# A change to a kernel

A Trainium2 kernel in raw Bass. Each change is traced through the code before it is run; then its result is given, and at the end why.

## The inputs

From the reference program:

~~~python
D_MODEL = 1024
BATCH = 1
SEQ = 512
DEPTH = 2
DEC_BATCH = 8
DEC_SEQ = 1
PAST_LEN = 256
PAGE_SIZE = 128
H_A = 4
DK_A = 128
DV_A = 128
RET_CHUNK = 128
ROPE_BASE = 10000.0
H_B = 4
DH_B = 64
DV_B = 2 * DH_B
Q_BLOCK = 128
N_BUCKETS = 32
MAX_DISTANCE = 128
H_C = 8
DH_C = 64
R_DECAY = 64
R_A = 64
R_V = 32
R_G = 160
LNX_EPS = 64e-5
W_AQ = H_A * DK_A
W_A = H_A * DV_A
W_BQK = H_B * 2 * DH_B
W_B = H_B * DV_B
W_C = H_C * DH_C
D_FF = 4 * D_MODEL
RET_COLS = 2 * W_AQ + 2 * W_A
DIFF_COLS = 2 * W_BQK + W_B
RWKV_COLS = 3 * W_C + R_DECAY + R_A + R_G
GATE_COLS = 3 * D_MODEL
IN_COLS = RET_COLS + DIFF_COLS + RWKV_COLS + GATE_COLS
EPS = 1e-6
kernel_name = 'hybrid_retention_diffattn_rwkv7_decoder_step'
~~~

The reference program's inputs, by name, type and shape:

~~~text
x_prompt: float32 [1, 512, 1024]
x_sample: float32 [8, 1, 1024]
c_prompt: float32 [1, 1024]
c_sample: float32 [8, 1024]
cache_k_diff: float32 [2, 20, 128, 4, 128]
cache_v_diff: float32 [2, 20, 128, 4, 128]
page_table: int32 [8, 2]
state_ret: float32 [2, 8, 4, 128, 128]
state_rwkv: float32 [2, 8, 8, 64, 64]
state_shift: float32 [2, 8, 1, 1824]
rel_bias: float32 [32, 4]
w_ada: float32 [2, 1024, 6144]
b_ada: float32 [2, 6144]
norm1: float32 [2, 1024]
norm2: float32 [2, 1024]
w_in: float32 [2, 1024, 8480]
qk_norm_q: float32 [2, 64]
qk_norm_k: float32 [2, 64]
lambda_q1: float32 [2, 64]
lambda_k1: float32 [2, 64]
lambda_q2: float32 [2, 64]
lambda_k2: float32 [2, 64]
subln_diff: float32 [2, 128]
mu_shift: float32 [2, 1824]
w0: float32 [2, 512]
w_decay_up: float32 [2, 64, 512]
a0: float32 [2, 512]
w_a_up: float32 [2, 64, 512]
w_g_up: float32 [2, 160, 512]
v0: float32 [1, 512]
w_v_down: float32 [1, 512, 32]
w_v_up: float32 [1, 32, 512]
k_k: float32 [2, 512]
k_a: float32 [2, 512]
r_k: float32 [2, 8, 64]
lnx_g: float32 [2, 512]
lnx_b: float32 [2, 512]
w_up_a: float32 [2, 512, 1024]
w_up_b: float32 [2, 512, 1024]
w_up_c: float32 [2, 512, 1024]
w_out: float32 [2, 1024, 1024]
w_ff1: float32 [2, 1024, 4096]
w_ff2: float32 [2, 4096, 1024]
~~~

## The kernel

This version passes the check below. Parts that the changes do not touch are left out, as marked.

~~~python
import math
from contextlib import ExitStack
import numpy as np
import concourse.bass as bass
from concourse import mybir
F32 = mybir.dt.float32
F32R = mybir.dt.float32r
I32 = mybir.dt.int32
ALU = mybir.AluOpType
ACT = mybir.ActivationFunctionType
AX = mybir.AxisListType
P = 128
# ... lines 13 to 15 left out
MT = SEQ // P
DEC = 8
T = SEQ + DEC
TH = T // 2
# ... lines 20 to 23 left out
HA, DA = 4, 128
HB, DB, DVB = 4, 64, 128
# ... lines 26 to 63 left out
def shape_constants():
# ... lines 65 to 83 left out
    before = same & (i[:, None] < i[None, :])
# ... lines 85 to 100 left out
    sc = DA ** -0.5
# ... lines 102 to 125 left out
    bb, hh, cc = r // 8, (r // 2) % 4, r % 2
# ... lines 127 to 136 left out
class Count:
    def __init__(self, sem):
        self.sem, self.base, self.i, self.per, self.j = sem, 0, None, 0, 0
    def next(self, by=1):
        self.j += by
        if self.i is None:
            self.base, self.j = self.base + self.j, 0
            return self.base
        return self.i * self.per + (self.base + self.j)
    def skip(self, n):
        assert self.i is None
        self.base += n
    def enter(self, i, per):
        self.i, self.per = i, per
    def leave(self, n):
        assert self.j == self.per, (self.j, self.per)
        self.base, self.i, self.j = self.base + n * self.per, None, 0
# ... lines 154 to 160 left out
def build(nc, a, consts, outs):
# ... lines 162 to 165 left out
    V, S, G, PE = nc.vector, nc.scalar, nc.gpsimd, nc.tensor
    with ExitStack() as ctx:
# ... lines 168 to 195 left out
        arena = sb("arena", AR)[:, :]
# ... lines 197 to 207 left out
        pb = [ctx.enter_context(nc.psum_tensor(f"pb{i}", [P, 512], F32))[:, :] for i in range(8)]
        def at(base, off, *dims):
            n = 1
            for d in dims:
                n *= d
            ap = base[:, off:off + n]
            if len(dims) == 2:
                return ap.rearrange("p (a b) -> p a b", a=dims[0])
            if len(dims) == 3:
                return ap.rearrange("p (a b c) -> p a b c", a=dims[0], b=dims[1])
            if len(dims) == 4:
                return ap.rearrange("p (a b c d) -> p a b c d", a=dims[0], b=dims[1], c=dims[2])
            return ap
        def C(name, *dims):
            return at(cst, COL[name][0], *(dims or (COL[name][1],)))
# ... lines 223 to 226 left out
        ident, ones, blk = C("ident"), C("ones"), C("blk")
        eps = small[:, 0:1]
        eps_ln = small[:, 1:2]
        lam = small[:, 2:3]
        def sem(name):
            return ctx.enter_context(nc.semaphore(name))
        sems = {n: sem(n) for n in (
            "split_high", "split_ready", "split_free", "y_split", "slot0_full", "slot1_full", "slot2_full", "slot3_full", "slot0_free", "slot1_free", "slot2_free", "slot3_free", "loaded", "states_loaded", "stored",
# ... lines 235 to 241 stand in the diff
        split_high, split_ready, split_free = sems["split_high"], sems["split_ready"], sems["split_free"]
        y_split_ready = sems["y_split"]
        loaded, stored = sems["loaded"], sems["stored"]
        states_loaded = sems["states_loaded"]
        dve_for_sp = sems["dve_for_sp"]
        page_full, page_free = [sems["page0_full"], sems["page1_full"]], sems["page_free"]
        scores_ready, scores_read, logits_ready = sems["scores_ready"], sems["scores_read"], sems["logits_ready"]
        exp_ready, weights_ready = sems["exp_ready"], sems["weights_ready"]
        turned, turned_read = sems["turned"], sems["turned_read"]
        values_ready, values_read = sems["values_ready"], sems["values_read"]
        slot_full = [sems[f"slot{n}_full"] for n in range(4)]
        slot_free = [sems[f"slot{n}_free"] for n in range(4)]
        def counts():
            c = {
                "split_high": Count(split_high), "split_ready": Count(split_ready), "split_free": Count(split_free),
                "pe_full": [Count(s) for s in slot_full], "sp_free": [Count(s) for s in slot_free],
                "dve_from_pe": Count(pe_for_dve), "pe_from_dve": Count(dve_for_pe),
                "act_from_pe": Count(pe_for_act), "pe_from_act": Count(act_for_pe),
                "act_from_dve": Count(dve_for_act), "dve_from_act": Count(act_for_dve),
                "dve": Chain(V, sems["dve_done"]), "act": Chain(S, sems["act_done"]),
                "loaded": Count(loaded), "stored": Count(stored),
                "sp_from_dve": Count(dve_for_sp),
            }
            return c
        def clear():
            with nc.Block() as block:
                @block.gpsimd
                def _(g):
                    for s in sems.values():
                        g.sem_clear(s)
        def mm(out, lhsT, rhs, start=True, stop=True):
            return PE.matmul(out, lhsT, rhs, start=start, stop=stop, skip_group_check=True)
        def tr(out, in_):
            return PE.transpose(out, in_, ident[0:in_.shape[0], 0:in_.shape[0]])
        def bc(ap, shape, *dims):
            for d in dims:
                ap = ap.unsqueeze(d)
            return ap.broadcast_to(shape)
        mult, add, sub, amax = ALU.mult, ALU.add, ALU.subtract, ALU.max
# ... lines 281 to 313 left out
        c["loaded"].skip(9 * 16)
        with nc.Block() as block:
# ... lines 316 to 320 left out
            def _(pe):
                for k in range(KD):
                    if k >= 4:
                        pe.wait_ge(dve_for_pe, c["pe_from_dve"].next())
# ... lines 325 to 327 left out
                pe.wait_ge(dve_for_pe, c["pe_from_dve"].next(5))
# ... lines 329 to 331 left out
                pe.wait_ge(dve_for_pe, c["pe_from_dve"].next())
# ... lines 333 to 340 left out
            def _(v):
                dv = c["dve"]
                for k in range(KD):
                    v.wait_ge(pe_for_dve, c["dve_from_pe"].next())
# ... lines 345 to 350 left out
                v.wait_ge(pe_for_dve, c["dve_from_pe"].next())
                dv(V.tensor_copy(csT.rearrange("p k s -> p (k s)"), pb[0][:, 0:72]))
                V.sem_inc(dve_for_pe, 1)
                v.wait_ge(pe_for_dve, c["dve_from_pe"].next())
# ... lines 355 to 358 left out
                V.sem_inc(dve_for_sp, 1)
            @block.sync
            def _(sp):
                sp.wait_ge(dve_for_sp, c["sp_from_dve"].next())
# ... lines 363 to 366 left out
        with nc.Fori(0, DEPTH) as l:
# ... lines 368 to 376 left out
            def load_w(sp, slot, src, k=8):
                sp.wait_ge(slot_free[slot], c["sp_free"][slot].next())
                n = src.shape[1]
                sp.dma_start(at(ring[slot], 0, k, 4096 // k)[:, :, 0:n],
                             src.rearrange("(k p) n -> p k n", p=P)).then_inc(slot_full[slot], 16)
            def load_w4(sp, slot, src):
                sp.wait_ge(slot_free[slot], c["sp_free"][slot].next())
                sp.dma_start(at(ring[slot], 0, 4, 512), src.rearrange("(k p) n -> p k n", p=P)).then_inc(slot_full[slot], 16)
# ... lines 385 to 419 left out
            with nc.Block() as block:
                @block.sync
                def _(sp):
                    n = 0
                    for name in PROW:
                        r0, nr = PROW[name]
                        if name == "v0":
                            src = a["v0"].rearrange("o (r c) -> (o r) c", c=P)
                        elif name == "mu":
                            mu = L("mu_shift")
                            sp.dma_start(arena[r0 + 14:r0 + 15, 0:32], mu[14 * P:RW].rearrange("(o c) -> o c", o=1)).then_inc(loaded, 16)
                            src = mu[0:14 * P].rearrange("(r c) -> r c", c=P)
                            n += 1
                        elif name == "r_k":
                            src = L("r_k").rearrange("(r h) d -> r (h d)", h=2)
                        else:
                            src = L(name).rearrange("(r c) -> r c", c=P)
                        sp.dma_start(arena[r0:r0 + src.shape[0], 0:P], src).then_inc(loaded, 16)
# ... lines 438 to 450 left out
            with nc.Block() as block:
# ... lines 452 to 455 left out
                def _(v):
                    dv = c["dve"]
                    v.wait_ge(pe_for_dve, c["dve_from_pe"].next())
# ... lines 459 to 477 left out
            with nc.Block() as block:
# ... lines 479 to 491 left out
                def _(pe):
                    for i in range(3):
                        for s in range(5):
# ... lines 495 to 500 left out
                            if s:
                                pe.wait_ge(dve_for_pe, c["pe_from_dve"].next())
# ... lines 503 to 506 left out
                def _(v):
                    with v.Fori(0, 3) as i:
                        c["dve_from_pe"].enter(i, 8)
                        c["dve"].enter(i, 8)
                        for s in range(5):
                            if s < 4:
                                v.wait_ge(pe_for_dve, c["dve_from_pe"].next())
# ... lines 514 to 516 left out
                            if s:
                                v.wait_ge(pe_for_dve, c["dve_from_pe"].next())
# ... lines 519 to 524 left out
            def norm_stage(gain, shift0, scale0, spill):
                with nc.Block() as block:
                    ht = at(arena, 4160, KD, T)
                    @block.vector
                    def _(v):
# ... lines 530 to 535 left out
                        dv(V.tensor_scalar(coef, modT[:, scale0:scale0 + KD, :], 1.0, None, add))
                        dv(V.tensor_tensor(coef, coef, bc(PR(gain), [P, KD, 9], 2), mult))
                        v.wait_ge(act_for_dve, c["dve_from_act"].next())
                        dv(V.reciprocal(rstd, rstd))
                        for part in range(2):
                            ks = slice(4 * part, 4 * part + 4)
                            dv(V.tensor_tensor(ht[:, ks], xT[:, ks], bc(rstd, [P, 4, T], 1), mult))
                            for k in range(4 * part, 4 * part + 4):
                                V.tensor_scalar(ht[:, k, 0:SEQ], ht[:, k, 0:SEQ], coef[:, k, 0:1],
                                                modT[:, shift0 + k, 0:1], mult, add)
                            dv(V.tensor_tensor(ht[:, ks, SEQ:T], ht[:, ks, SEQ:T], coef[:, ks, 1:9], mult))
                            dv(V.tensor_tensor(ht[:, ks, SEQ:T], ht[:, ks, SEQ:T],
                                               modT[:, shift0 + 4 * part:shift0 + 4 * part + 4, 1:9], add))
                            V.sem_inc(dve_for_act, 1)
                        for part in range(2):
                            ks = slice(4 * part, 4 * part + 4)
# ... lines 552 to 554 left out
                    def _(pe):
                        sq = at(arena, 0, KD, T)
                        for k in range(KD):
                            if k % 4 == 0:
                                pe.wait_ge(dve_for_pe, c["pe_from_dve"].next())
# ... lines 560 to 564 left out
                    def _(s):
# ... lines 566 to 570 left out
                        for part in range(2):
                            ks = slice(4 * part, 4 * part + 4)
# ... lines 573 to 575 left out
                    if spill:
                        @block.sync
                        def _(sp):
                            sp.dma_start(x_spill, x_raw).then_inc(stored, 16)
                            sp.wait_ge(stored, c["stored"].next(16))
            norm_stage("norm1", 0, 8, True)
            def token_major(col0, n_blocks):
                with nc.Block() as block:
# ... lines 584 to 588 left out
                    def _(pe):
                        for n in range(2 * n_blocks):
# ... lines 591 to 593 left out
                            for m in range(5):
                                if u == 0:
                                    pe.wait_ge(act_for_pe, c["pe_from_act"].next())
                                for k in range(4):
                                    tk = slice((4 * u + k) * T + m * P, (4 * u + k) * T + (m + 1) * P)
                                    for x, (h, w) in enumerate(((0, wh), (1, wh), (0, wl))):
# ... lines 600 to 605 left out
                        c["pe_from_act"].skip(5)
# ... lines 607 to 618 left out
                                c["act"](S.activation(arena[0:r, (b * 5 + m) * 512:(b * 5 + m + 1) * 512],
                                                      pb[m][0:r, :], ACT.Copy))
                                S.sem_inc(act_for_pe, 1)
                            if b + 1 < n_blocks:
                                split_hi(s, w_split, 2 * b + 3, (b + 1) % 2, 1, first=False)
                    @block.vector
                    def _(v):
                        for n in range(2 * n_blocks):
# ... lines 627 to 646 stand in the diff
            rot = [at(arena, 10240, 5, 512), at(arena, 12800, 5, 512)]
            qkT = at(arena, 0, 8, T)
            with nc.Block() as block:
                pe_part, dve_part = heads_to_columns(None, rot, qkT)
# ... lines 651 to 657 stand in the diff
                @block.vector
                def _(v):
                    dv = c["dve"]
                    tmp = at(arena, 15360, 5, HA, 64)
                    for n, (cn, sn) in enumerate((("cosq", "sinq"), ("cosk", "sink"))):
                        x = at(arena, n * 2560, 20, 2, 64).rearrange("p (m h) t d -> p m h t d", m=5)
                        o = at(arena, 10240 + n * 2560, 20, 2, 64).rearrange("p (m h) t d -> p m h t d", m=5)
                        cs = bc(C(cn, 5, 64), [P, 5, HA, 64], 2)
                        sn_ = bc(C(sn, 5, 64), [P, 5, HA, 64], 2)
                        x1, x2, o1, o2 = x[:, :, :, 0, :], x[:, :, :, 1, :], o[:, :, :, 0, :], o[:, :, :, 1, :]
                        dv(V.tensor_tensor(o1, x1, cs, mult))
                        dv(V.tensor_tensor(tmp, x2, sn_, mult))
                        dv(V.tensor_tensor(o1, o1, tmp, sub))
                        dv(V.tensor_tensor(o2, x1, sn_, mult))
                        dv(V.tensor_tensor(tmp, x2, cs, mult))
                        dv(V.tensor_tensor(o2, o2, tmp, add))
                    dve_part(v)
                    kt = at(arena, 12800, MT, HA, P)
                    dv(V.tensor_tensor(kt, kt, bc(C("tail"), [P, MT, HA, P], 1, 3), mult))
# ... lines 677 to 705 stand in the diff
                    dv(V.tensor_copy(od, at(pb[0], 0, HA, DEC)))
                    V.sem_inc(dve_for_pe, 1)
                    v.wait_ge(pe_for_dve, c["dve_from_pe"].next())
                    dv(V.tensor_copy(oa[0:DEC, MT, :], pb[1][0:DEC, :]))
                @block.tensor
# ... lines 711 to 737 stand in the diff
                                   qkT[:, h, SEQ + b:SEQ + b + 1])
                    t.then_inc(pe_for_dve, 1)
                    pe.wait_ge(dve_for_pe, c["pe_from_dve"].next())
                    for h in range(HA):
                        t = tr(pb[1][0:DEC, h * P:(h + 1) * P], od[:, h, :])
                    t.then_inc(pe_for_dve, 1)
                @block.sync
                def _(sp):
                    sr = L("state_ret").rearrange("b h d e -> d b h e")
                    so = Lo(ret_s).rearrange("b h d e -> d b h e")
                    for b in range(DEC):
# ... lines 749 to 758 stand in the diff
                dv(V.tensor_reduce(ms, sq.rearrange("p m (g d) -> p (m g) d", d=width), AX.X, add))
                V.sem_inc(dve_for_act, 1)
                v.wait_ge(act_for_dve, c["dve_from_act"].next())
                dv(V.reciprocal(ms, ms))
                og = o.rearrange("p m (g d) -> p (m g) d", d=width)
                dv(V.tensor_tensor(og, og, bc(ms, [P, groups, width], 2), mult))
            def act_root(s, ms, width):
                s.wait_ge(dve_for_act, c["act_from_dve"].next())
                c["act"](S.activation(ms, ms, ACT.Sqrt, bias=eps, scale=1.0 / width))
                S.sem_inc(act_for_dve, 1)
            with nc.Block() as block:
                oa = at(x_raw, 0, 5, 512)
                sg = at(arena, 10240, 5, 512)
                sq = at(arena, 12800, 5, 512)
                ms = small[:, 160:180]
                pe_part, dve_part = heads_to_columns(None, [oa], yT)
# ... lines 775 to 780 stand in the diff
                    act_root(s, ms, DA)
                @block.vector
                def _(v):
                    dv = c["dve"]
                    head_rms(v, dv, oa, sq, ms, 20, DA)
                    dv(V.tensor_tensor(sg, sg, Z(3), mult))
                    dv(V.tensor_tensor(oa, oa, sg, mult))
                    dve_part(v)
                @block.tensor
# ... lines 790 to 792 left out
            zq, zk, zv = Z(0), Z(1), Z(2)
            qkT2 = at(arena, 10240, 8, T)
            biasT = at(arena, 14912, HB, SEQ)
            with nc.Block() as block:
                sq = at(arena, 7680, 5, 512)
                ms = [small[:, 160:200], small[:, 200:240]]
                pe_part, dve_part = heads_to_columns(None, [zq, zk], qkT2)
                @block.vector
                def _(v):
                    dv = c["dve"]
                    dv(V.tensor_scalar(BR("qn"), BR("qn"), DB ** -0.5, None, mult))
                    for n, (z, g) in enumerate(((zq, "qn"), (zk, "kn"))):
                        head_rms(v, dv, z, sq, ms[n], 40, DB)
                        zg = z.rearrange("p m (g d) -> p (m g) d", d=DB)
                        dv(V.tensor_tensor(zg, zg, bc(BR(g), [P, 40, DB], 1), mult))
                    V.sem_inc(dve_for_sp, 1)
# ... lines 809 to 817 left out
                def _(sp):
# ... lines 819 to 821 left out
                    sp.wait_ge(dve_for_sp, c["sp_from_dve"].next())
                    for z, op, os in ((zk, k_p, k_s), (zv, v_p, v_s)):
                        sp.dma_start(Lo(op).rearrange("o (m p) h d -> p (o m) (h d)", p=P), z[:, 0:MT, :]).then_inc(stored, 16)
                        sp.dma_start(Lo(os).rearrange("b o h d -> b (o h d)"), z[0:DEC, MT, :]).then_inc(stored, 16)
                    sp.wait_ge(stored, c["stored"].next(64))
            ob = at(arena, 0, 5, 512)
            with nc.Block() as block:
# ... lines 829 to 832 left out
                units = [(h, qb) for h in range(HB) for qb in range(MT)]
                NU = len(units)
# ... lines 835 to 837 left out
                def _(v):
                    dv = c["dve"]
                    for n in range(NU + 1):
                        if n < NU:
                            h, qb = units[n]
                            kw = (qb + 1) * P
# ... lines 844 to 847 left out
                            for cc in range(2):
                                V.tensor_tensor(sn[:, cc, 0:kw], pb[2 * (n % 2) + cc][:, 0:kw], biasT[:, h, SEQ - kw:SEQ],
                                                add).then_inc(scores_read, 1)
                            v.wait_ge(scores_read, 2 * (n + 1))
                            dv(V.tensor_reduce(t8[:, 0:2], sn[:, :, 0:kw], AX.X, amax))
                            V.tensor_scalar(t8[:, 2:4], t8[:, 0:2], -1.0, None, mult).then_inc(logits_ready, 1)
                        if n:
                            h, qb = units[n - 1]
                            kw = (qb + 1) * P
# ... lines 857 to 860 left out
                            dv(V.tensor_scalar(pn[:, 1, 0:kw], pn[:, 1, 0:kw], t8[:, 7:8], None, mult))
                            if n >= 3:
                                v.wait_ge(turned, n - 2)
                            V.scalar_tensor_tensor(aw[(n - 1) % 2][:, 0:kw], pn[:, 0, 0:kw], t8[:, 6:7], pn[:, 1, 0:kw],
# ... lines 865 to 867 left out
                def _(s):
                    for n in range(NU + 2):
                        if n < NU:
                            kw = (units[n][1] + 1) * P
# ... lines 872 to 874 left out
                            for cc in range(2):
                                t = S.activation(p_[:, n % 2, cc, 0:kw], s_[:, n % 2, cc, 0:kw], ACT.Exp,
                                                 bias=st8(n)[:, 2 + cc:3 + cc], accum_out=st8(n)[:, 4 + cc:5 + cc])
                            t.then_inc(exp_ready, 1)
                        if 1 <= n <= NU:
                            qb = units[n - 1][1]
                            s.wait_ge(turned, n)
                            if n >= 3:
                                s.wait_ge(values_ready, n - 2)
                            S.activation(aT[(n - 1) % 2][:, 0:qb + 1, :], at(pb[4 + (n - 1) % 2], 0, MT, P)[:, 0:qb + 1, :],
                                         ACT.Copy).then_inc(turned_read, 1)
                        if n >= 2:
                            h, qb = units[n - 2]
                            s.wait_ge(values_ready, n - 1)
                            S.activation(ob[:, qb, h * P:(h + 1) * P], pb[6 + n % 2][:, 0:P], ACT.Copy)\
# ... lines 890 to 904 stand in the diff
                            pe.wait_ge(weights_ready, n)
                            if n >= 3:
                                pe.wait_ge(turned_read, n - 2)
                            for kb in range(qb + 1):
                                t = tr(pb[4 + (n - 1) % 2][:, kb * P:(kb + 1) * P], aw[(n - 1) % 2][:, kb * P:(kb + 1) * P])
                            t.then_inc(turned, 1)
                        if n >= 2:
                            h, qb = units[n - 2]
                            pe.wait_ge(turned_read, n - 1)
                            if n >= 4:
                                pe.wait_ge(values_read, n - 3)
                            for kb in range(qb + 1):
                                t = mm(pb[6 + n % 2][:, 0:P], aT[n % 2][:, kb, :], zv[:, kb, h * P:(h + 1) * P],
                                       start=(kb == 0), stop=(kb == qb))
                            t.then_inc(values_ready, 1)
            with nc.Block() as block:
# ... lines 921 to 934 left out
                def _(sp):
                    n = 0
                    for src in (a["cache_k_diff"], a["cache_v_diff"]):
                        for b in range(DEC):
                            if n >= 2:
                                sp.wait_ge(page_free, n - 1)
                            for g in range(NPG):
                                pid = sp.value_load(pages[0:1, b * NPG + g:b * NPG + g + 1], min_val=0,
                                                    max_val=a["cache_k_diff"].shape[1] - 1)
                                sp.dma_start(pg[b % 2][:, g, :], src[bass.ds(l, 1), bass.ds(pid, 1)]
# ... lines 945 to 947 left out
                def _(v):
# ... lines 949 to 951 left out
                    for b in range(DEC):
                        v.wait_ge(pe_for_dve, c["dve_from_pe"].next())
                        v.wait_ge(page_full[b % 2], 32 * (b // 2 + 1))
                        dv(V.tensor_tensor(prod, pg[b % 2], bc(pb[b % 2], [P, NPG, 512], 1), mult))
                        dv(V.tensor_reduce(scr[:, :, b, :], prod.rearrange("p g (x d) -> p g x d", d=DB), AX.X, add))
                        V.sem_inc(page_free, 1)
                        V.sem_inc(dve_for_pe, 1)
                    for g in range(NPG):
                        sg_ = scr[:, g].rearrange("p b (h c) -> p b h c", c=2)
                        dv(V.tensor_tensor(sg_, sg_, bc(biasD[:, g, :], [P, DEC, HB, 2], 1, 3), add))
                    dv(V.tensor_tensor(prod[0:DEC, 0, :], zqd[0:DEC, :], zk[0:DEC, MT, :], mult))
                    dv(V.tensor_reduce(own, prod[0:DEC, 0, :].rearrange("p (x d) -> p x d", d=DB), AX.X, add))
                    ow = own.rearrange("p (h c) -> p h c", c=2)
                    dv(V.tensor_tensor(ow, ow, bc(bias0[0:DEC], [DEC, HB, 2], 2), add))
                    dv(V.tensor_tensor(sown[0:DEC], bc(own, [DEC, DEC, 8], 1), bc(ident[0:DEC, 0:DEC], [DEC, DEC, 8], 2), mult))
                    V.sem_inc(dve_for_pe, 1)
                    v.wait_ge(pe_for_dve, c["dve_from_pe"].next())
# ... lines 969 to 975 left out
                    dv(V.tensor_scalar(comb[0:64], C("c1")[0:64], lam[0:64], None, mult))
                    dv(V.tensor_tensor(comb[0:64], C("c0")[0:64], comb[0:64], sub))
                    dv(V.tensor_scalar(comb2[0:64], comb[0:64], srow[0:64, PAST:PAST + 1], None, mult))
                    V.sem_inc(dve_for_pe, 1)
                    v.wait_ge(pe_for_dve, c["dve_from_pe"].next())
# ... lines 981 to 983 left out
                    for b in range(DEC):
                        v.wait_ge(pe_for_dve, c["dve_from_pe"].next())
# ... lines 986 to 988 left out
                    v.wait_ge(pe_for_dve, c["dve_from_pe"].next())
# ... lines 990 to 997 left out
                def _(pe):
                    pe.wait_ge(dve_for_pe, c["pe_from_dve"].next())
                    for b in range(DEC):
                        if b >= 2:
                            pe.wait_ge(dve_for_pe, c["pe_from_dve"].next())
                        mm(pb[b % 2], ident[0:DEC, b:b + 1].broadcast_to([DEC, P]), zqd[0:DEC, :]).then_inc(pe_for_dve, 1)
                    pe.wait_ge(dve_for_pe, c["pe_from_dve"].next(3))
# ... lines 1005 to 1008 left out
                    pe.wait_ge(dve_for_pe, c["pe_from_dve"].next())
                    for g in range(NPG):
                        mm(pb[1][:, g * 32:(g + 1) * 32], srow[0:64, g * P:(g + 1) * P], comb[0:64])
                    mm(pb[1][0:DEC, 64:96], C("selb")[0:64], comb2[0:64]).then_inc(pe_for_dve, 1)
                    pe.wait_ge(dve_for_pe, c["pe_from_dve"].next())
# ... lines 1014 to 1023 left out
                    pe.wait_ge(dve_for_pe, c["pe_from_dve"].next())
# ... lines 1025 to 1105 left out
            with nc.Block() as block:
                @block.sync
                def _(sp):
# ... lines 1109 to 1121 left out
                    sp.wait_ge(dve_for_sp, c["sp_from_dve"].next())
                    sp.dma_start(Lo(shift_p).rearrange("b o c -> b (o c)"), last_rows[0:1, 0:RW]).then_inc(stored, 16)
                    sp.dma_start(Lo(shift_s).rearrange("b o c -> b (o c)"), last_rows[1:9, 0:RW]).then_inc(stored, 16)
                    sp.wait_ge(dve_for_sp, c["sp_from_dve"].next())
                    sp.dma_start(v_spill, arena[:, 15600:15600 + HP * T]).then_inc(stored, 16)
                    sp.wait_ge(stored, c["stored"].next(48))
                @block.tensor
                def _(pe):
                    credit = c["pe_from_act"]
                    pe.wait_ge(loaded, c["loaded"].base + 128)
# ... lines 1132 to 1149 left out
                    pe.wait_ge(dve_for_pe, c["pe_from_dve"].next())
# ... lines 1151 to 1155 left out
                    pe.wait_ge(dve_for_pe, c["pe_from_dve"].next())
# ... lines 1157 to 1165 left out
                    pe.wait_ge(dve_for_pe, c["pe_from_dve"].next())
# ... lines 1167 to 1172 left out
                    pe.wait_ge(dve_for_pe, c["pe_from_dve"].next())
# ... lines 1174 to 1178 left out
                def _(s):
                    ac = c["act"]
                    def tiles(dst, fn, name=None):
                        for ct in range(HP):
                            s.wait_ge(pe_for_act, c["act_from_pe"].next())
                            for half in range(2):
                                hs = slice(half * TH, (half + 1) * TH)
# ... lines 1186 to 1218 left out
                def _(v):
# ... lines 1220 to 1229 left out
                    v.wait_ge(pe_for_dve, c["dve_from_pe"].next())
# ... lines 1231 to 1238 left out
                    V.sem_inc(dve_for_sp, 1)
# ... lines 1240 to 1254 left out
                    v.wait_ge(loaded, c["loaded"].base + 128)
                    dv(V.tensor_tensor(y3, y3, v_, sub))
                    dv(V.scalar_tensor_tensor(vkeep, y3, vm, v_, mult, add))
                    V.sem_inc(dve_for_sp, 1)
# ... lines 1259 to 1291 left out
                    v.wait_ge(pe_for_dve, c["dve_from_pe"].next())
# ... lines 1293 to 1300 left out
                    v.wait_ge(pe_for_dve, c["dve_from_pe"].next())
# ... lines 1302 to 1312 left out
            with nc.Block() as block:
# ... lines 1314 to 1318 left out
                def _(sp):
                    so = Lo(rwkv_s).rearrange("b (q g) i j -> g i b q j", g=2)
                    sp.wait_ge(dve_for_sp, c["sp_from_dve"].next())
                    for g in range(2):
                        for b in range(DEC):
                            sp.dma_start(so[g, :, b], ds_[g * 64:(g + 1) * 64, b]).then_inc(stored, 16)
                @block.tensor
                def _(pe):
                    def turn_tile(n):
                        src, first, dst = turns[n]
# ... lines 1329 to 1334 left out
                    for b in range(DEC):
                        if b >= 2:
                            pe.wait_ge(dve_for_pe, c["pe_from_dve"].next())
# ... lines 1338 to 1347 left out
                    pe.wait_ge(dve_for_pe, c["pe_from_dve"].next(3))
# ... lines 1349 to 1367 left out
                def _(v):
# ... lines 1369 to 1371 left out
                    for b in range(DEC):
# ... lines 1373 to 1376 left out
                        v.wait_ge(pe_for_dve, c["dve_from_pe"].next())
# ... lines 1378 to 1389 left out
                    V.sem_inc(dve_for_sp, 1)
                    v.wait_ge(pe_for_dve, c["dve_from_pe"].next())
# ... lines 1392 to 1401 left out
            with nc.Block() as block:
                @block.tensor
                def _(pe):
                    turn = c["pe_from_dve"]
                    for m in range(MT):
                        tok = slice(m * P, (m + 1) * P)
# ... lines 1408 to 1417 left out
                        for lv in range(6):
# ... lines 1419 to 1424 left out
                            for g in range(2):
                                pe.wait_ge(dve_for_pe, turn.next())
                                for hp in range(HP):
                                    hs = slice(hp * P, (hp + 1) * P)
# ... lines 1429 to 1432 left out
                        for cc in range(2):
# ... lines 1434 to 1447 left out
                            for hp in range(HP):
                                hs = slice(hp * P, (hp + 1) * P)
# ... lines 1450 to 1466 left out
                def _(v):
                    dv = c["dve"]
                    done = c["dve_from_pe"]
                    v.wait_ge(stored, states_stored)
# ... lines 1471 to 1508 left out
                    V.sem_inc(dve_for_sp, 1)
# ... lines 1510 to 1517 left out
                def _(sp):
                    sp.wait_ge(dve_for_sp, c["sp_from_dve"].next())
                    o = Lo(rwkv_p).rearrange("o (q g) i j -> g i (o q) j", g=2)
                    for g in range(2):
                        sp.dma_start(o[g], at(arena, 7264, HP, P)[g * 64:(g + 1) * 64, :, g * 64:(g + 1) * 64]).then_inc(stored, 16)
                    sp.wait_ge(stored, c["stored"].next(32))
            with nc.Block() as block:
# ... lines 1525 to 1545 left out
                def _(v):
# ... lines 1547 to 1563 left out
                    v.wait_ge(pe_for_dve, c["dve_from_pe"].next())
# ... lines 1565 to 1572 left out
            with nc.Block() as block:
# ... lines 1574 to 1615 left out
                def _(v):
# ... lines 1617 to 1626 left out
                    for q in range(6):
# ... lines 1628 to 1631 left out
                        for ct in range(4):
# ... lines 1633 to 1636 left out
                            v.wait_ge(pe_for_dve, c["dve_from_pe"].next())
                            for half in range(2):
                                hs = slice(half * TH, (half + 1) * TH)
# ... lines 1640 to 1657 left out
            with nc.Block() as block:
# ... lines 1659 to 1664 left out
                def _(pe):
                    for n in range(4):
                        if n < 2:
                            pe.wait_ge(dve_for_pe, c["pe_from_dve"].next())
# ... lines 1669 to 1683 left out
                def _(v):
# ... lines 1685 to 1693 left out
                    for b in range(2):
                        for ct in range(4):
                            v.wait_ge(pe_for_dve, c["dve_from_pe"].next())
# ... lines 1697 to 1752 left out
            with nc.Block() as block:
# ... lines 1754 to 1778 left out
                def _(v):
# ... lines 1780 to 1782 left out
                    for og in range(2):
                        for ct in range(4):
                            v.wait_ge(pe_for_dve, c["dve_from_pe"].next())
# ... lines 1786 to 1793 left out
        with nc.Block() as block:
            @block.tensor
            def _(pe):
                for m in range(5):
                    if m >= 3:
                        pe.wait_ge(dve_for_pe, c["pe_from_dve"].next())
# ... lines 1800 to 1804 left out
            def _(v):
                for m in range(5):
                    r = P if m < MT else DEC
                    v.wait_ge(pe_for_dve, c["dve_from_pe"].next())
# ... lines 1809 to 1811 left out
                    V.sem_inc(dve_for_sp, 1)
            @block.sync
            def _(sp):
                for m in range(5):
                    sp.wait_ge(dve_for_sp, c["sp_from_dve"].next())
                    if m < MT:
                        sp.dma_start(y_p[0, m * P:(m + 1) * P, :], arena[:, m * D:(m + 1) * D]).then_inc(stored, 16)
                    else:
                        sp.dma_start(y_s.rearrange("b o d -> b (o d)"), arena[0:DEC, m * D:(m + 1) * D]).then_inc(stored, 16)
                sp.wait_ge(stored, c["stored"].next(80))
# ... lines 1822 to 1847 left out
~~~

## The check

Each version is built for the chip and then run in the instruction-level simulator with its race detector on. The run must end, and the outputs must be finite and agree with the reference within bounds. A version can fail by a data race, a semaphore race, a deadlock, NaN or inf, wrong values, a read of memory that it has not written, or a refusal by the build. The simulator fills memory that was never written with NaN and refuses most reads of bytes that still belong to an earlier tile.

## Change 1, to the kernel above

~~~diff
--- before.py
+++ after.py
@@ -235,7 +235,8 @@
             "pe_for_dve", "dve_for_pe", "pe_for_act", "act_for_pe", "dve_for_act", "act_for_dve",
             "dve_done", "act_done", "dve_for_sp", "page0_full", "page1_full", "page_free",
             "scores_ready", "scores_read", "logits_ready", "exp_ready", "weights_ready", "turned", "turned_read",
-            "values_ready", "values_read")}
+            "values_ready", "values_read", "chunk_scores", "chunk_weighted", "decode_added")}
+        chunk_scores, chunk_weighted, decode_added = sems["chunk_scores"], sems["chunk_weighted"], sems["decode_added"]
         pe_for_dve, dve_for_pe = sems["pe_for_dve"], sems["dve_for_pe"]
         pe_for_act, act_for_pe = sems["pe_for_act"], sems["act_for_pe"]
         dve_for_act, act_for_dve = sems["dve_for_act"], sems["act_for_dve"]
@@ -627,20 +628,24 @@
                             split_lo(v, w_split, n, n // 2 % 2, n % 2, last=(n % 2 == 1))
             def heads_to_columns(block_fns, srcs, dst, heads=4, m_tiles=5):
                 def pe_part(pe):
+                    pe.wait_ge(dve_for_pe, c["pe_from_dve"].next())
                     for n, src in enumerate(srcs):
-                        pe.wait_ge(dve_for_pe, c["pe_from_dve"].next())
                         for h in range(heads):
+                            if n:
+                                pe.wait_ge(dve_for_pe, c["pe_from_dve"].next())
                             for m in range(MT):
                                 tr(pb[h][:, m * P:(m + 1) * P], src[:, m, h * P:(h + 1) * P])
                             t = tr(pb[4 + h][:, 0:DEC], src[0:DEC, MT, h * P:(h + 1) * P])
-                        t.then_inc(pe_for_dve, 1)
+                            t.then_inc(pe_for_dve, 1)
                 def dve_part(v):
-                    for n, src in enumerate(srcs):
-                        V.sem_inc(dve_for_pe, 1)
-                        v.wait_ge(pe_for_dve, c["dve_from_pe"].next())
+                    V.sem_inc(dve_for_pe, 1)
+                    for n in range(len(srcs)):
                         for h in range(heads):
+                            v.wait_ge(pe_for_dve, c["dve_from_pe"].next())
                             V.tensor_copy(dst[:, 4 * n + h, 0:SEQ], pb[h])
                             c["dve"](V.tensor_copy(dst[:, 4 * n + h, SEQ:T], pb[4 + h][:, 0:DEC]))
+                            if n < len(srcs) - 1:
+                                V.sem_inc(dve_for_pe, 1)
                 return pe_part, dve_part
             token_major(RET0, 4)
             Z = lambda b: at(arena, b * 2560, 5, 512)
@@ -651,7 +656,7 @@
                 vmask = at(ring[0], 0, DEC, 512)
                 dstate = at(y_raw, 4 * T, 2, 4, HA, P)
                 qc = at(arena, 10240, HA, SEQ)
-                sc = at(arena, 15360, HA, P)
+                sc = [at(arena, 15360, HA, P), at(arena, 16896, HA, P)]
                 st = at(arena, 15872, HA, P)
                 od = at(arena, 16384, HA, DEC)
                 oa = at(x_raw, 0, 5, 512)
@@ -677,29 +682,30 @@
                     q4 = at(arena, 0, HA, T)[:, :, 0:SEQ].rearrange("p h (n i) -> p h n i", n=MT)
                     dv(V.tensor_tensor(qc.rearrange("p h (n i) -> p h n i", n=MT), q4,
                                        bc(C("cross", HA, P), [P, HA, MT, P], 2), mult))
+                    dv(V.tensor_tensor(vmask[0:DEC], bc(Z(2)[0:DEC, MT, :], [DEC, DEC, 512], 1),
+                                       bc(ident[0:DEC, 0:DEC], [DEC, DEC, 512], 2), mult))
                     V.sem_inc(dve_for_pe, 1)
                     for n in range(MT):
+                        v.wait_ge(chunk_scores, n + 1)
+                        V.tensor_tensor(sc[n % 2], at(pb[3 * (n % 2)], 0, HA, P), C("inner", HA, P), mult)\
+                         .then_inc(chunk_weighted, 1)
                         v.wait_ge(pe_for_dve, c["dve_from_pe"].next())
-                        dv(V.tensor_tensor(sc, at(pb[0], 0, HA, P), C("inner", HA, P), mult))
-                        V.sem_inc(dve_for_pe, 1)
-                        v.wait_ge(pe_for_dve, c["dve_from_pe"].next())
-                        dv(V.tensor_copy(oa[:, n, :], pb[1]))
+                        V.tensor_copy(oa[:, n, :], pb[1])
                         if n == 0:
                             dv(V.tensor_copy(st, at(pb[2], 0, HA, P)))
                         else:
                             dv(V.tensor_tensor(st, st, bc(C("chunk"), [P, HA, P], 2), mult))
                             dv(V.tensor_tensor(st, st, at(pb[2], 0, HA, P), add))
                         V.sem_inc(dve_for_pe, 1)
+                        if n == 0:
+                            v.wait_ge(loaded, c["loaded"].base + 16 * DEC)
+                        v.wait_ge(pe_for_dve, c["dve_from_pe"].next())
+                        for h in range(2 * (n % 2), 2 * (n % 2) + 2):
+                            V.scalar_tensor_tensor(dstate[:, n // 2, :, h, :], dstate[:, n // 2, :, h, :],
+                                                   C("gamma")[:, h:h + 1], at(pb[4 + h], 0, 4, P), mult, add)\
+                             .then_inc(decode_added, 1)
+                    v.wait_ge(decode_added, 2 * MT)
                     V.sem_inc(dve_for_sp, 1)
-                    dv(V.tensor_tensor(vmask[0:DEC], bc(Z(2)[0:DEC, MT, :], [DEC, DEC, 512], 1),
-                                       bc(ident[0:DEC, 0:DEC], [DEC, DEC, 512], 2), mult))
-                    V.sem_inc(dve_for_pe, 1)
-                    v.wait_ge(loaded, c["loaded"].base + 16 * DEC)
-                    for hf in range(2):
-                        v.wait_ge(pe_for_dve, c["dve_from_pe"].next())
-                        for h in range(HA):
-                            dv(V.scalar_tensor_tensor(dstate[:, hf, :, h, :], dstate[:, hf, :, h, :],
-                                                      C("gamma")[:, h:h + 1], at(pb[4 * hf + h], 0, 4, P), mult, add))
                     V.sem_inc(dve_for_pe, 1)
                     V.sem_inc(dve_for_sp, 1)
                     v.wait_ge(pe_for_dve, c["dve_from_pe"].next())
@@ -711,27 +717,35 @@
                 def _(pe):
                     pe_part(pe)
                     pe.wait_ge(dve_for_pe, c["pe_from_dve"].next())
-                    for n in range(MT):
+                    for n in range(-1, MT):
+                        if n + 1 < MT:
+                            tok = slice((n + 1) * P, (n + 2) * P)
+                            if n >= 1:
+                                pe.wait_ge(chunk_weighted, n)
+                            for h in range(HA):
+                                t = mm(pb[3 * ((n + 1) % 2)][:, h * P:(h + 1) * P], qkT[:, 4 + h, tok], qkT[:, h, tok])
+                            t.then_inc(chunk_scores, 1)
+                        if n < 0:
+                            continue
                         tok = slice(n * P, (n + 1) * P)
-                        for h in range(HA):
-                            t = mm(pb[0][:, h * P:(h + 1) * P], qkT[:, 4 + h, tok], qkT[:, h, tok])
-                        t.then_inc(pe_for_dve, 1)
-                        pe.wait_ge(dve_for_pe, c["pe_from_dve"].next())
+                        pe.wait_ge(chunk_weighted, n + 1)
+                        if n:
+                            pe.wait_ge(dve_for_pe, c["pe_from_dve"].next())
                         for h in range(HA):
                             hs = slice(h * P, (h + 1) * P)
-                            mm(pb[1][:, hs], sc[:, h, :], Z(2)[:, n, hs], stop=(n == 0))
+                            mm(pb[1][:, hs], sc[n % 2][:, h, :], Z(2)[:, n, hs], stop=(n == 0))
                             if n:
                                 mm(pb[1][:, hs], qc[:, h, tok], st[:, h, :], start=False)
                             t = mm(pb[2][:, hs], rot[1][:, n, hs], Z(2)[:, n, hs])
                         t.then_inc(pe_for_dve, 1)
-                        pe.wait_ge(dve_for_pe, c["pe_from_dve"].next())
-                    pe.wait_ge(dve_for_pe, c["pe_from_dve"].next())
-                    for hf in range(2):
-                        for h in range(HA):
+                        if n >= 2:
+                            pe.wait_ge(decode_added, 2 * (n - 1))
+                        for h in range(2 * (n % 2), 2 * (n % 2) + 2):
                             hs = slice(h * P, (h + 1) * P)
-                            t = mm(pb[4 * hf + h], rot[1][0:DEC, MT, hs], vmask[0:DEC, 4 * hf:4 * hf + 4, hs])
+                            t = mm(pb[4 + h], rot[1][0:DEC, MT, hs], vmask[0:DEC, 4 * (n // 2):4 * (n // 2) + 4, hs])
                         t.then_inc(pe_for_dve, 1)
-                    pe.wait_ge(dve_for_pe, c["pe_from_dve"].next())
+                    pe.wait_ge(decode_added, 2 * MT)
+                    c["pe_from_dve"].skip(1)
                     for b in range(DEC):
                         for h in range(HA):
                             t = mm(pb[0][:, h * DEC + b:h * DEC + b + 1], dstate[:, b // 4, b % 4, h, :],
@@ -749,10 +763,8 @@
                         sp.dma_start(dstate[:, b // 4, b % 4], sr[:, b]).then_inc(loaded, 16)
                     sp.wait_ge(dve_for_sp, c["sp_from_dve"].next())
                     sp.dma_start(Lo(ret_p).rearrange("o h d e -> d (o h) e"), st).then_inc(stored, 16)
-                    sp.wait_ge(dve_for_sp, c["sp_from_dve"].next())
                     for b in range(DEC):
                         sp.dma_start(so[:, b], dstate[:, b // 4, b % 4]).then_inc(stored, 16)
-                    sp.wait_ge(stored, c["stored"].next(16 + 16 * DEC))
             c["loaded"].skip(16 * DEC)
             def head_rms(v, dv, o, sq, ms, groups, width):
                 dv(V.tensor_tensor(sq, o, o, mult))
@@ -775,6 +787,7 @@
                 @block.sync
                 def _(sp):
                     prefetch(sp, w_in[:, DIFF0:DIFF0 + 512], w_in[:, DIFF0 + 512:DIFF0 + 1024])
+                    sp.wait_ge(stored, c["stored"].next(16 + 16 * DEC))
                 @block.scalar
                 def _(s):
                     c["act"](S.activation(sg, Z(3), ACT.Sigmoid))
@@ -890,15 +903,15 @@
                              .then_inc(values_read, 1)
                 @block.tensor
                 def _(pe):
-                    for n in range(NU + 2):
-                        if n < NU:
-                            h, qb = units[n]
+                    for n in range(-1, NU + 2):
+                        if n + 1 < NU:
+                            h, qb = units[n + 1]
                             kw = (qb + 1) * P
-                            if n >= 2:
-                                pe.wait_ge(scores_read, 2 * (n - 1))
+                            if n >= 1:
+                                pe.wait_ge(scores_read, 2 * n)
                             for cc in range(2):
                                 r = slice(cc * DB, (cc + 1) * DB)
-                                t = mm(pb[2 * (n % 2) + cc][:, 0:kw], qkT2[r, h, qb * P:(qb + 1) * P], qkT2[r, 4 + h, 0:kw])
+                                t = mm(pb[2 * ((n + 1) % 2) + cc][:, 0:kw], qkT2[r, h, qb * P:(qb + 1) * P], qkT2[r, 4 + h, 0:kw])
                             t.then_inc(scores_ready, 1)
                         if 1 <= n <= NU:
                             qb = units[n - 1][1]
~~~

### Trace

1. Hunks in order.
 - Three semaphores are added: `chunk_scores`, `chunk_weighted`, `decode_added`.
 - `heads_to_columns` hands over per head instead of per source, through pb[0..7], `pe_for_dve` and `dve_for_pe`.
 - `sc` becomes two buffers, arena 15360 and 16896.
 - The DVE side of the retention block moves `vmask` earlier, folds the decode state update into the chunk loop and changes its increments.
 - The PE side puts scores in pb[0] and pb[3] one chunk ahead, decode products in pb[4..7], and uses `skip(1)`.
 - The SP side drops one `dve_for_sp` wait and moves the `stored` wait to the next block.
 - The attention PE loop starts at n=-1.

2. New semaphores. They sit in `sems`, so `clear()` covers them. Their waits are absolute (`n + 1`, `2 * MT`), as are those on `scores_ready`. Where `clear()` is called inside the layer loop is left out. Nothing printed makes the new ones differ from the others in that respect.

3. `heads_to_columns`, two sources. DVE increments once, then four times during n=0, and none during n=1 (`if n < len(srcs) - 1`): 5. PE waits once up front and once per head when `n` is 1: 5. PE posts `pe_for_dve` 8 times and DVE waits 8 times. Does source 1 overwrite pb[0] while DVE still reads it? PE's wait for n=1, h=0 needs the increment that follows the h=0 copies, and the second copy goes through the `c["dve"]` chain. In order, both banks pb[h] and pb[4+h] are released together. With one source: 1 increment and 1 wait, 4 posts and 4 waits. The helper balances by itself.

4. `sc` space. sc[1] covers 16896..17408. st is 15872..16384 and od is 16384..16416, so neither is touched. A later block uses `arena[:, 15600:15600 + HP * T]`; with four heads' pairs and T=520 that ends at 17680, so the arena reaches far enough. `tmp`, at 15360..16640, is finished before the chunk loop by the chained operations.

5. Chunk loop, scores. PE at n=-1 writes pb[0] and posts 1. At n=0 it writes chunk 1 to pb[3] without a wait. pb[3] was last read by the final copies of `dve_part`, and the wait after `pe_part` comes behind those. At n=1 it writes pb[0] again after `chunk_weighted` >= 1, the increment attached to the multiplication that read pb[0]. At n=2 it needs 2 before pb[3]. These are ordered.

6. Is sc[0] overwritten under PE at chunk 2? DVE reaches chunk 2 after waiting for chunk 1's decode post on `pe_for_dve`, and PE completes matmuls in program order, so chunk 0's reads are done. st and pb[1], pb[2]: PE at n=1 waits for the increment following DVE's st copy, so they are handed over properly. `pe_for_dve` has two posts per chunk and two DVE waits per chunk: 8 and 8.

7. Decode part. `vmask` is written before the increment PE awaits. At n=0 heads 0,1 go to pb[4],pb[5]; at n=1 heads 2,3 go to pb[6],pb[7]; at n=2 pb[4],pb[5] return after `decode_added` >= 2; at n=3 the wait is 4. Each chunk adds 2, so the totals are 2,4,6,8. `dstate` index n//2 gives halves 0,0,1,1 with matching `vmask` slices. DVE waits for `loaded` at n=0 before touching `dstate`. No fault here, and no cycle of waits.

8. Now the `dve_for_pe` ledger, from the value B reached after `pe_part`. DVE increments:
 - after qc and vmask: B+1
 - after chunks 0,1,2,3: B+2, B+3, B+4, B+5
 - after `v.wait_ge(decode_added, 2 * MT)`, the retained `V.sem_inc(dve_for_pe, 1)`: B+6
 - after `dv(V.tensor_copy(od, at(pb[0], 0, HA, DEC)))`: B+7

 PE counts:
 - the wait after `pe_part`: B+1
 - `if n:` waits at chunks 1,2,3: B+2, B+3, B+4
 - `c["pe_from_dve"].skip(1)`: B+5
 - the wait before `tr(pb[1][0:DEC, ...], od[:, h, :])`: B+6

 Could the skip cover both unwaited increments? `skip(n)` adds exactly n to `base`, here 1. Two increments go unwaited, chunk 3's and the retained one. Recounting the old code gives 12 on each side (1, 8, 1, 1, 1), so the method is sound; the new sides are 7 and 6.

9. Following the consequence. PE issues the decode matmuls into pb[0] and reaches its wait for B+6. DVE supplies B+6 just after `decode_added` reaches 8, before it waits for those matmuls. So nothing makes PE wait for the od copy. DVE waits for `pe_for_dve` from the last matmul, then reads pb[0] and writes od at arena 16384..16416. PE's transposes read those same columns with no edge from the write. On the likely schedule PE reads old bytes of `tmp`, and on every schedule the read and the write are unordered.

10. SP ledger. DVE still has two `V.sem_inc(dve_for_sp, 1)` lines, while SP waits once in this block, as the second wait was removed. No `skip` for `sp_from_dve` is printed. The stores of st and `dstate` in this block are still ordered, since the first increment already follows `decode_added` >= 8. In the q/k block, however, `sp.wait_ge(dve_for_sp, ...)` asks for a value already reached, so the zk store can read while `head_rms` and the gain product write it: a second unordered pair. The surplus `dve_for_pe` also lets the following `pe_part` start transposing `oa` before the gate product.

11. The moved `stored` wait. The next block writes sg 10240..12800 and sq up to 15360, below st at 15872; yT lies in lines left out. The count 16+128 matches 1+8 stores. biasT at 14912..16960 belongs to a later block. This closes as far as printed.

12. Attention loop. Unit u is scored at n=u-1 and waits for `scores_read` >= 2*(u-1) when u>=2, releasing banks 2*(u%2) and the next. First unit 0 at n=-1, last unit 15 at n=14; the other branches are unchanged. It balances.

13. Weighing. The od read is met first and holds on every schedule; the zk store and the early `oa` transposes come later and are of the same kind. The increments all come from DVE in one order, so the surplus makes a wait pass early and gives unordered data accesses, with no hang. The forecast is a data race on od between the DVE copy and the PE transpose.

Verdict before the run: it fails with a data race (chance of passing: 3 in 100).

### Result

The version failed with a data race.

~~~text
RaceCondition: Single-core race (core 0)
WRITE(arena) without proper synchronization with prior op READ(arena) which is PE instruction #840, but this WRITE is only synchronized with PE instructions through #839.
Prior Instruction I-1932 :  PE Matmult wait:S[dve_for_pe]>=25 out=[dt.float32@pb1_set:[[512, 8], [1, 128]]] in=[dt.float32@cst_set:[[4324, 128], [1, 128]], dt.float32@arena_set+16384:[[18688, 128], [1, 8]]] start_tensor_calc=True stop_tensor_calc=True is_transpose=True tile_size=(128, 32) tile_position=(0, 0) 
Current Instruction I-1765 : DVE TensorCopy wait:S[pe_for_dve]>=42 out=[dt.float32@arena_set+16384:[[18688, 128], [1, 32]]] in=[dt.float32@pb0_set:[[512, 128], [1, 32]]]  update:S[dve_done]++1
~~~

## Trying a fix

Steps 8 to 10 found it. The PE transpose's `dve_for_pe` >= 25 is step 8's B+6 (B = 19), met by the retained increment; its read at `arena_set+16384` therefore lacks an edge to DVE's I-1765, the `od` copy. Step 10's surplus `dve_for_sp` is the same slip.

~~~diff
--- before.py
+++ after.py
@@ -706,6 +706,4 @@
                              .then_inc(decode_added, 1)
                     v.wait_ge(decode_added, 2 * MT)
-                    V.sem_inc(dve_for_sp, 1)
-                    V.sem_inc(dve_for_pe, 1)
                     V.sem_inc(dve_for_sp, 1)
                     v.wait_ge(pe_for_dve, c["dve_from_pe"].next())
~~~

DVE now adds six to `dve_for_pe`, and PE counts one, three, the skip and one: both end at B+6, which follows the `od` copy. `decode_added` already guards PE's reads of `dstate`. `dve_for_sp` is one against one, so the zk store waits again. No printed wait needs a removed increment. The remaining risk is a reuse in left-out lines of `yT` or slot 0 that the first race hid; it looks small. Chance of passing: 88 in 100.

The patched version passed the check.

The pass confirms that the `od` handover holds once the ledger is level; the patched version was not run on a chip. It cures the fault, since PE's wait again follows the copy, and gives up no overlap or part of the change. `c["pe_from_dve"].skip(2)` with a skip for `sp_from_dve` would be another place. The `dve_for_sp` deletion was not tested alone. The remark on `yT` and slot 0 was a guess at left-out lines.

## Why change 1 failed

The deciding rule comes from the code: a wait on a count orders only what precedes the increment of that ordinal. Before the change each side counted 12 after `pe_part`, so PE's last wait took the ordinal of the increment behind the `od` copy, and SP had a wait for each `dve_for_sp`.

A chip would be harmed too. The Trainium skill's architecture overview says that engines run in parallel and synchronize only through semaphores, so PE can transpose old `tmp` bytes into `oa`'s decode rows. The chip case was not run.

The trace in hindsight. The forecast was right. Step 8 decided it, and step 9 named the very pair in the message; both hold.

Step 10's second fault, the surplus `dve_for_sp` that lets the zk store run early, follows from the code but no message shows it. The patched version lacks it, with one increment for one wait. It also lacks the early `oa` transposes. The pass settles in the checker the doubts on `sc`, the PSUM banks, the moved `stored` wait and the attention loop. Step 2 rested on the left-out place of `clear()`, step 11 on the left-out place of yT.

To carry over. When a change drops waits or increments on a counting semaphore, with or without a skip to cover them, list both engines' increments and waits from a common base and check that each later wait's ordinal belongs to an increment that comes after the accesses it guards. Do the same for every other semaphore that lost a wait.
